# A change to a kernel

A Trainium2 kernel in raw Bass. Each change is traced through the code before it is run; then its result is given, and at the end why.

## The inputs

From the reference program:

~~~python
D_MODEL = 1024
BATCH = 1
SEQ = 512
DEPTH = 1
HEAD_DIM = 64
ATTN_HEADS = 8
ATTN_KV_HEADS = 2
ATTN_GROUP = ATTN_HEADS // ATTN_KV_HEADS
RET_HEADS = 8
ATTN_WIDTH = ATTN_HEADS * HEAD_DIM
KV_WIDTH = ATTN_KV_HEADS * HEAD_DIM
RET_WIDTH = RET_HEADS * HEAD_DIM
MIX_WIDTH = ATTN_WIDTH + RET_WIDTH
IN_PROJ = ATTN_WIDTH + 2 * KV_WIDTH + 4 * RET_WIDTH
WINDOW = 128
BLOCK = 128
RET_CHUNK = 128
ROPE_THETA = 10000.0
D_FF = -(-8 * D_MODEL // (3 * 256)) * 256
EPS = 1e-6
NEG_INF = -1e30
D_FF_2 = 2816
MLSTM_HEADS = 4
MLSTM_DQK = 128
MLSTM_DV = 256
MLSTM_CHUNK = 64
CONV_WIDTH = 4
FOX_HEADS = 16
FOX_DH = 64
FOX_BLOCK = 128
N_MOD = 9
MLSTM_QK = MLSTM_HEADS * MLSTM_DQK
MLSTM_V = MLSTM_HEADS * MLSTM_DV
FOX_W = FOX_HEADS * FOX_DH
MIX_SPLITS = (MLSTM_QK, MLSTM_QK, MLSTM_V, MLSTM_V, MLSTM_HEADS, MLSTM_HEADS, FOX_W, FOX_W, FOX_W, FOX_HEADS, D_MODEL, D_MODEL)
MIX_WIDTH_2 = 2 * MLSTM_QK + 2 * MLSTM_V + 2 * MLSTM_HEADS + 3 * FOX_W + FOX_HEADS + 2 * D_MODEL
def setup_inputs(seed=0):
    out = dict(first_inputs(seed))
    for name, value in second_inputs(seed + 1).items():
        if name != "x":
            out[name + "_2"] = value
    return out
def setup_inputs(seed=0):
    import zlib
    import numpy as np
    out = dict(_drawn_inputs(seed))
    spreads = {}
    factors = {'attn_norm_w': 2.814,
     'q_norm_w': 8.0,
     'k_norm_w': 8.0,
     'attn_sink': 8.0,
     'ret_norm_w': 6.735,
     'ffn_norm_w': 4.19,
     'b_ada_2': 4.579,
     'ffn1_norm_g_2': 8.0,
     'mix_norm_g_2': 8.0,
     'conv_b_2': 64.0,
     'mlstm_norm_g_2': 64.0,
     'fox_q_norm_g_2': 8.0,
     'fox_k_norm_g_2': 8.0,
     'ffn2_norm_g_2': 8.0,
     'conv_w_2': 8.0}
    for name, (base, spread) in spreads.items():
        noise = np.random.default_rng([zlib.crc32(name.encode()), seed]).standard_normal(out[name].shape)
        drawn = base * np.exp(spread * noise) if base else spread * noise
        out[name] = __import__('jax').numpy.asarray(drawn.astype(out[name].dtype))
    for name, factor in factors.items():
        out[name] = (out[name] * factor).astype(out[name].dtype)
    return out
~~~

## The kernel

This version passes the check below. Parts that the changes do not touch are left out, as marked.

~~~python
from contextlib import ExitStack
import numpy as np
import concourse.bass as bass
from concourse import mybir
F32 = mybir.dt.float32
F32R = mybir.dt.float32r
BF16 = mybir.dt.bfloat16
ALU = mybir.AluOpType
ACT = mybir.ActivationFunctionType
AX = mybir.AxisListType
P = 128
S = 512
D = 1024
KC = D // P
NB = S // P
DH = 64
# ... lines 17 to 23 left out
AH = 8
# ... lines 25 to 46 left out
for _name, _count in (("attn_norm", KC), ("ffn_norm", KC), ("ffn1_norm", KC), ("mix_norm", KC), ("ffn2_norm", KC),
                      ("q_norm", 1), ("k_norm", 1), ("ret_norm", RH // 2), ("sink", AH), ("decay_f", RH),
# ... lines 49 to 54 left out
PRIMED = ("act_lo", "ada_acc", "evac0", "evac1", "f_qk", "m_conv", "m_nMd", "m_out", "m_qk", "m_turned", "m_values",
          "m_weighted", "m_gated", "m_normed", "m_y", "mg", "mg_lo", "norm_sum", "probs_scaled", "rope_out", "row_split", "ssum",
          "w_lo", "x_lo", "y_lo", "yb_lo", "z_lo")
def build(nc, x_in, cols_in, const_in, rel_in, w_in, wd_in, ada_in, c_in, gates_in, out):
    ctx = ExitStack()
    with ctx:
# ... lines 61 to 63 left out
        def sem(name):
            if name not in sems:
                sems[name] = ctx.enter_context(nc.semaphore(name))
            return sems[name]
        def primed(count):
            return count + 1
# ... lines 70 to 79 left out
        ident = sb("ident", [P, P])
        ones = sb("ones", [P, P])
        blk = sb("blk", [P, P])
        identb = sb("identb", [P, P], BF16)
        ge = sb("ge", [P, P])
        geb = sb("geb", [P, P], BF16)
        leb = sb("leb", [P, P], BF16)
# ... lines 87 to 122 left out
        qall = sb("qall", [P, AH // 2, S], F32, abs_)
# ... lines 124 to 131 left out
        prob = sb("prob", [P, 2, S], F32, abs_)
# ... lines 133 to 135 left out
        kf = sb("kf", [P, S], F32, abs_)
# ... lines 137 to 194 left out
        mix.close()
        bank = [ctx.enter_context(nc.psum_tensor(f"bank{i}", [P, S], F32)) for i in range(8)]
        proj = bank[0:2]
        def c1(name, i=0, rows=slice(0, P)):
            if isinstance(i, int):
                return col[rows, COL[name] + i:COL[name] + i + 1]
            return col[rows, bass.ds(i + COL[name], 1)]
        def chunk(t, m):
            flat = t[:].rearrange("p c s -> p (c s)") if len(t.shape) == 3 else t
            return flat[:, m * S:m * S + S] if isinstance(m, int) else flat[:, bass.ds(m * S, S)]
        BESIDE = (((0, 0, 7),), ((0, 7, 8), (1, 0, 3), 0, (1, 3, 5)), ((1, 5, 8), (2, 0, 2), 1, (2, 2, 3)), ((2, 3, 6), 2, (2, 6, 8)))
        RET_BESIDE = (((0, 0, 8),), ((1, 0, 6),), ((1, 6, 8), (2, 0, 4)), ((2, 4, 8),))
        QT = 1 + AH // 2
        def keys(b):
            return max(0, b - 1), min(NB - 1, b + 1)
        def halves(e):
            return slice(e * DH, e * DH + DH), slice(DH - e * DH, P - e * DH)
# ... lines 212 to 217 stand in the diff
            if c < KC - 1:
                return "z_used", (r - 1) * (KC - 1) + c + 1
            return ("gates", 1) if r == 3 else ("mm_done", SLAB[FIRST[r]] + 2)
        block = ctx.enter_context(nc.Block())
        @block.sync
        def _(sp):
            for name in PRIMED:
                sp.sem_inc(sem(name), 1)
            def load(n, s, src, width):
                if not isinstance(n, int) or n >= 2:
                    sp.wait_ge(sem("w_lo"), primed(n - 1))
                sp.dma_start(raw[:, s, 0:width], src).then_inc(sem(f"raw_in{s}"), 16)
            def downs_before(n0):
                return sum(N_DOWN for d in ("down0", "down1", "down2") if SLAB[d] < n0)
            def load_wide(i, per, n0, k):
                n = n0 - downs_before(n0) + k
                src = w_in[n] if i is None else w_in[bass.ds(i * per + n, 1)].rearrange("a p n -> (a p) n")
# ... lines 235 to 255 left out
            for dst, at, n in ((blk, P, P), (rot, 2 * P, P), (sin, 5 * P + S, S), (cos, 5 * P, S), (ident, 0, P), (ge, 3 * P, P),
                               (leconst, 4 * P, P)):
                sp.dma_start(dst[:], const_in[:, at:at + n]).then_inc(sem("const_in"), 16)
# ... lines 259 to 297 left out
        def _(pool):
            def low_loop(n0, count, width):
                with pool.Fori(0, count // 2) as i:
                    for s in range(2):
                        pool.wait_ge(sem("w_hi"), i * 2 + (n0 + s + 1))
                        nc.gpsimd.tensor_tensor(wlo[:, s, 0:width], raw[:, s, 0:width], whi[:, s, 0:width].bitcast(F32),
# ... lines 304 to 328 left out
        def _(pe):
            def slab(n, s, b, uses, ih, il, chunks, first=True, last=True, ready=None, part=None):
# ... lines 331 to 335 left out
                for j in range(lo, hi):
# ... lines 337 to 339 left out
                    W = slice(j * P, j * P + P)
                    for a, (w, v) in enumerate(((whi, ih), (whi, il), (wlo, ih))):
                        mm = nc.tensor.matmul(proj[b][:], w[:, s, W], v[:, k, :], start=first and j == 0 and a == 0,
                                              stop=last and j == len(chunks) - 1 and a == 2, skip_group_check=True)
                if hi == len(chunks):
                    mm.then_inc(sem("mm_done"), 1)
# ... lines 346 to 348 left out
            def norm_sum(r):
                pe.wait_ge(sem("ssum"), primed((KC - 1) * (r + 1)))
                nc.tensor.matmul(bank[6][:], ones[:], ssum[:], start=True, stop=False, skip_group_check=True)
            def norm_sum_last(r):
                pe.wait_ge(sem("sq"), KC * (r + 1))
                nc.tensor.matmul(bank[6][:], ones[:], sqn[:, (KC - 1) % 2, :], start=False, stop=True,
                                 skip_group_check=True).then_inc(sem("norm_sum"), 1)
            def unscaled(r, hi, lo, dst, at, j, done, rows=P):
                for k in range(KC):
# ... lines 358 to 365 left out
                    if r > 1:
                        for a, w in enumerate((hi, lo)):
                            nc.tensor.matmul(bank[5][0:rows, at:at + 2], w(k), shs[:, r - 2, k, :], start=k == 0 and a == 0,
                                             stop=k == KC - 1 and a == 1, skip_group_check=True)
                    for a, (w, v) in enumerate(((hi, xh), (hi, xl), (lo, xh))):
                        mm = nc.tensor.matmul(dst, w(k), v[:, k, :], start=k == 0 and a == 0, stop=k == KC - 1 and a == 2,
                                              skip_group_check=True)
                    if k == KC - 1:
                        mm.then_inc(sem(done), 1)
                    elif j == 1:
                        mm.then_inc(sem("z_used"), 1)
            def unscaled_slab(r, s, dst, at, j):
                pe.wait_ge(sem("w_lo"), primed(SLAB[FIRST[r]] + s + 1))
                unscaled(r, lambda k: whi[:, s, k * P:(k + 1) * P], lambda k: wlo[:, s, k * P:(k + 1) * P], dst, at, j, "mm_done")
            def down(run):
                with pe.Fori(0, KC // 2) as i:
                    for s in range(2):
                        for f in range(2):
                            n = i * 4 + (SLAB[f"down{run}"] + 2 * s + f)
                            slab(n, f, s, i + (TILE[f"down{run}"] + s) // 2, acth, actl,
                                 range(f * HALF, f * HALF + HALF), first=f == 0, last=f == 1,
                                 ready=("act_lo", run * FC))
            def transpose_values(src, dst_bank, done):
                for b in range(NB):
                    tr = nc.tensor.transpose(dst_bank[:, b * P:(b + 1) * P], src[:, b * P:(b + 1) * P], ident[:])
                tr.then_inc(sem(done), 1)
            pe.wait_ge(sem("ones"), 1)
            def sums_and_turn(p):
                pe.wait_ge(sem("rope_raw"), p + 1)
# ... lines 395 to 401 stand in the diff
                    pe.wait_ge(sem("probs"), t * 8 + 2 * b)
                elif t == 0:
                    pe.wait_ge(sem("rope_out"), primed(2))
                else:
                    pe.wait_ge(sem("ret_decayed"), t * 2)
# ... lines 407 to 421 stand in the diff
                    pe.wait_ge(sem("pT_copied"), t * 8 + (k - 1))
                else:
                    pe.wait_ge(sem("rope_out"), primed(t * 2 + QT))
                for j in range(window(k) // P):
                    tr = nc.tensor.transpose(bank[5 + k % 2][:, j * P:(j + 1) * P], prob[:, k % 2, j * P:(j + 1) * P], ident[:])
                tr.then_inc(sem("pT_ready"), 1)
            def win_values(t, b):
                lo, hi = keys(b)
                pe.wait_ge(sem("pT_copied"), t * 8 + (2 * b + 2))
                if b == 0:
                    if t > 0:
                        pe.wait_ge(sem("y_lo"), primed(t * 2 - 1))
                        pe.wait_ge(sem("ret_ln"), t)
                    pe.wait_ge(sem("vtok"), t + 1)
                for j in range(hi - lo + 1):
                    for e in range(2):
                        H = slice(e * DH, e * DH + DH)
                        mm = nc.tensor.matmul(bank[7][H, b * P:(b + 1) * P], vtok[:, lo + j, H], pT[:, e, j * P:(j + 1) * P],
                                              start=j == 0, stop=j == hi - lo, skip_group_check=True)
                mm.then_inc(sem("values"), 2)
            def ret_turn(t, j):
                pe.wait_ge(sem(f"evac{j}"), primed(t * 2 + (TILE["ret"] // 2 + 1)))
                if j == 0:
                    pe.wait_ge(sem("rope_out"), primed(t * 2 + QT))
# ... lines 446 to 448 left out
            def ret_keys_turn(t):
                pe.wait_ge(sem("rope_out"), primed(t * 2 + (QT + 2)))
                for b in range(NB):
                    tr = nc.tensor.transpose(bank[5][:, b * P:(b + 1) * P], rkf[:, b * P:(b + 1) * P], ident[:])
                tr.then_inc(sem("ret_kT"), 1)
            def ret_scores():
                for b in range(NB):
                    for e in range(2):
                        H, B = slice(e * DH, e * DH + DH), slice(b * P, (b + 1) * P)
                        mm = nc.tensor.matmul(bank[2 + e][:, B], rkf[H, B], rqf[H, B], start=True, stop=True, skip_group_check=True)
                        if b == NB - 1:
                            mm.then_inc(sem("ret_scores"), 1)
            def ret_states(t):
# ... lines 462 to 464 left out
                for e in range(2):
                    for b in range(NB):
                        mm = nc.tensor.matmul(kv[:, e, :, b], kz[:, b, e, :], rvtok[:, b, e * DH:e * DH + DH], start=True, stop=True,
                                              skip_group_check=True)
                mm.then_inc(sem("ret_kv"), 1)
            def ret_inner(t):
                pe.wait_ge(sem("ret_decayed"), t * 2 + 2)
                for b in range(NB):
                    for e in range(2):
                        H, B = slice(e * DH, e * DH + DH), slice(b * P, (b + 1) * P)
                        nc.tensor.matmul(bank[4][H, B], rvtok[:, b, H], prob[:, e, B], start=b == 0, stop=False, skip_group_check=True)
            def ret_cross(t):
                pe.wait_ge(sem("ret_pads"), 3)
                pe.wait_ge(sem("ret_qx"), t * 4 + 4)
                pe.wait_ge(sem("ret_state"), t * 2 + 2)
                for c in range(NB):
                    for e in range(2):
                        H, C = slice(e * DH, e * DH + DH), slice(c * P, (c + 1) * P)
                        at = 1 + e * NB * DH + c
                        mm = nc.tensor.matmul(bank[4][H, C], rst[:, at:at + NB * (DH - 1) + 1:NB], qx[:, e, C], start=False,
                                              stop=c == NB - 1, skip_group_check=True)
                mm.then_inc(sem("ret_values"), 1)
            def ret_sum(t):
                pe.wait_ge(sem("y_lo"), primed(t * 2 + 1))
                pe.wait_ge(sem("ret_sq"), t + 1)
                nc.tensor.matmul(bank[7][:], blk[:], rsq[:], start=True, stop=True).then_inc(sem("ret_ss"), 1)
            def mixing_step(t, more=True):
# ... lines 492 to 499 stand in the diff
                        wide("ret", t, 4, 1, part=(3, 6))
                    elif b == 0:
                        if t > 0:
                            wide("ret", t, 4, 0, part=(0, 4))
                            ret_sum(t - 1)
                        wide("ret", t, 4, 0, part=(4, KC))
                    else:
                        for j, lo, hi in RET_BESIDE[b]:
# ... lines 508 to 514 stand in the diff
                transpose_values(vraw, bank[4], "vT")
                wide("ret", t, 4, 3, part=(0, 5))
                ret_states(t)
                ret_inner(t)
                if more:
                    win_scores(t + 1, 0)
                wide("ret", t, 4, 3, part=(5, KC))
                ret_cross(t)
            for p in range(N_ATT):
                if p == 0:
                    wide("att", 0, 2, 0, ready=("z_lo", 0), part=(0, KC - 1))
                    norm_sum(0)
                    norm_sum_last(0)
                    wide("att", 0, 2, 0, ready=("z_lo", 0), part=(KC - 1, KC))
                    continue
                wide("att", 0, 2, p, part=(0, KC // 2))
                if p == 1:
                    pe.wait_ge(sem("const_ready"), 1)
                sums_and_turn(p - 1)
                if p == N_ATT - 1:
                    win_scores(0, 0)
# ... lines 536 to 539 left out
            for t in range(AH // 2 - 1):
                mixing_step(t)
            mixing_step(AH // 2 - 1, more=False)
            for s, lo, hi in ((0, 0, 2), (0, 2, KC - 1), (1, 0, KC // 2), (0, KC - 1, KC), (1, KC // 2, KC)):
                if (s, lo) == (0, 2):
                    ret_sum(AH // 2 - 1)
# ... lines 546 to 573 left out
            def mlstm_values(hd, b):
# ... lines 575 to 578 left out
                for j in range(3):
                    w = mv[:, b, j * P:(j + 1) * P] if j < 2 else ones[:]
                    mm = nc.tensor.matmul(bank[5 + j][:, b * P:S], w, sT[:, b % 2, 0:S - b * P], start=b == 0, stop=b == NB - 1,
                                          skip_group_check=True)
                mm.then_inc(sem("m_values"), 1)
            def mlstm_head(hd):
# ... lines 585 to 595 left out
                for b in range(NB):
                    tr = nc.tensor.transpose(bank[6][:, b * MH:(b + 1) * MH], arow[:, b * P:(b + 1) * P], ident[0:MH, 0:MH])
# ... lines 598 to 617 left out
            UA = AH * NB
            def fox_scores(t, tt, b):
                W = (b + 1) * P
# ... lines 621 to 624 left out
                for e in range(2):
                    H = slice(e * DH, e * DH + DH)
                    nc.tensor.matmul(bank[2 + e][:, 0:W], fq[H, tt, b * P:W], fk[H, tt, 0:W], start=True, stop=False,
                                     skip_group_check=True)
                for e in range(2):
                    H = slice(e * DH, e * DH + DH)
                    nc.tensor.matmul(bank[2 + e][:, 0:W], selp[H, tt, :], fsp[H, 0:W], start=False, stop=False,
                                     skip_group_check=True)
                for e in range(2):
                    nc.tensor.matmul(bank[2 + e][:, W - P:W], identb[:], leb[:], start=False, stop=True,
                                     skip_group_check=True).then_inc(sem("scores"), 1)
            def fox_turn(t, k):
# ... lines 637 to 639 left out
                for j in range(b + 1):
                    tr = nc.tensor.transpose(bank[5 + k % 2][:, j * P:(j + 1) * P], fprob[:, k % 2, j * P:(j + 1) * P], ident[:])
                tr.then_inc(sem("pT_ready"), 1)
            def fox_values(t, b):
# ... lines 644 to 647 left out
                for j in range(b + 1):
                    for e in range(2):
                        H = slice(e * DH, e * DH + DH)
                        mm = nc.tensor.matmul(bank[7][H, b * P:(b + 1) * P], fv[:, j, H], fpT[:, e, j * P:(j + 1) * P],
                                              start=j == 0, stop=j == b, skip_group_check=True)
                mm.then_inc(sem("values"), 2)
# ... lines 654 to 661 left out
            def fox_pair(i, tt, more=True):
                t = i * 2 + tt
                s = 3 * tt + 3
                for b in range(NB):
# ... lines 666 to 671 left out
                    for part in BESIDE[b]:
                        if isinstance(part, tuple):
                            j, lo, hi = part
                            if more:
# ... lines 676 to 679 left out
                        elif more and part < 2:
                            fox_sums(t + 1, i, s + part, part)
                        elif more:
# ... lines 683 to 696 left out
            fox_pair(FH // 4 - 1, 1, more=False)
# ... lines 698 to 709 left out
        def _(act):
            def split(i, per, n0, k, width):
# ... lines 712 to 715 left out
                nc.scalar.activation(whi[:, s, 0:width], raw[:, s, 0:width], ACT.Copy).then_inc(sem("w_hi"), 1)
            def width(name):
                return DC if name.startswith("down") else WC
            def steps(name, per, count, body, after=None, i0=0):
                def ahead_in(i, last):
                    def ahead(k):
                        if last and k >= per - 2:
                            if after:
                                split(0, 2, SLAB[after], k - (per - 2), width(after))
                        else:
                            split(i, per, SLAB[name] + i0 * per + 2, k, width(name))
# ... lines 727 to 736 left out
            def inverse_root(name, i, src, dst, width):
                nc.scalar.activation(dst, src, ACT.Ln, scale=1.0 / width, bias=epsc[:]).then_inc(sem(name + "_ln"), 1)
                act.wait_ge(sem(name + "_ln"), i + 1)
                nc.scalar.activation(dst, dst, ACT.Exp, scale=-0.5).then_inc(sem(name + "_rstd"), 1)
            def z_high(r, m, weight):
                nc.scalar.activation(chunk(xh, m), chunk(h, m), ACT.Identity, scale=weight(m)).then_inc(sem("z_hi"), 1)
            def norm(r, shift=None, splits={}):
                act.wait_ge(sem("norm_sum"), primed(r + 1))
                inverse_root("norm", r, bank[6][:], rstd[:], D)
                for c in range(KC):
# ... lines 747 to 755 left out
                    nc.scalar.activation(xh[:, c, :], tmp[c % 3], ACT.Identity, bias=sh).then_inc(sem("x_hi"), 1)
            act.preload_act_table_set("natural_log_exp_and_others")
            act.wait_ge(sem("ones"), 1)
            def attn_weight(m):
                return c1("attn_norm", m)
# ... lines 761 to 769 left out
            act.wait_ge(sem("norm_sum"), primed(1))
            inverse_root("norm", 0, bank[6][:], rstd[:], D)
            def rope_tile(p):
                act.wait_ge(sem(f"evac{p % 2}"), primed(p // 2 + 1))
                act.wait_ge(sem("rope_out"), primed(max(p - 1, 0)))
                nc.scalar.activation(rsq[:], pT[:, p % 2, :], ACT.Square)
                nc.scalar.activation(rraw[:, p % 2, :], pT[:, p % 2, :], ACT.Identity,
                                     scale=c1("q_norm" if p else "k_norm")).then_inc(sem("rope_raw"), 1)
                split(0, 2, 0, p + 2, WC)
            def rope_roots(p):
                act.wait_ge(sem("rope_ss"), p + 1)
                if p > 0:
                    act.wait_ge(sem("rope_out"), primed(p))
                inverse_root("rope", p, bank[5][:], rr[:], DH)
            def win_exps(t, k):
                e = k % 2
                act.wait_ge(sem("negmax"), t * 8 + (k + 1))
# ... lines 787 to 794 stand in the diff
                if k >= 2:
                    act.wait_ge(sem("values"), t * 8 + (k - 1))
                nc.scalar.activation(pT[:, k % 2, 0:window(k)], bank[5 + k % 2][:, 0:window(k)],
                                     ACT.Copy).then_inc(sem("pT_copied"), 1)
            def ret_bands(t):
                act.wait_ge(sem("decay_log"), t * 4 + 4)
                nc.scalar.activation(band[:], band[:], ACT.Exp).then_inc(sem("decay"), 1)
            def ret_query_decays(t):
                for d in range(2):
                    at = (t * 2 + d) * P
                    nc.scalar.activation(xi[:, at:at + P], rel[:, (2 + d) * P:(3 + d) * P], ACT.Exp,
                                         scale=lgp[:, d * 4 + t:d * 4 + t + 1]).then_inc(sem("ret_consts"), 1)
            def ret_key_decays():
                for d in range(2):
                    H = slice(d * DH, d * DH + DH)
                    nc.scalar.activation(zeta[:, d * RH:(d + 1) * RH], lg[:, d * RH:(d + 1) * RH], ACT.Exp,
                                         scale=rel[:, 4 * P + d:4 * P + d + 1]).then_inc(sem("ret_consts"), 1)
                    nc.scalar.activation(gam[H, :], lg[H, d * RH:(d + 1) * RH], ACT.Exp, scale=float(P)).then_inc(sem("ret_consts"), 1)
# ... lines 813 to 815 left out
            def mixing_step(t, more=True, tail=True):
# ... lines 817 to 835 left out
                if more:
# ... lines 837 to 862 left out
            with act.Fori(0, AH // 2 - 2) as i:
                mixing_step(i + 1)
            mixing_step(AH // 2 - 1, more=False)
            ret_roots(AH // 2 - 1)
# ... lines 867 to 895 left out
            def ff_first(run):
                n = SLAB[f"ff{run}"]
                act.wait_ge(sem("evac0"), primed(TILE[f"ff{run}"] // 2 + 1))
                if run > 0:
                    act.wait_ge(sem("z_bias"), (0, 1, 5)[run])
                    nc.scalar.activation(gsil[:, 0, :], aprod[:, 1, :], ACT.Silu, bias=fb[:, 0:1]).then_inc(sem("ff_sil"), 1)
# ... lines 902 to 920 left out
            def scale_of(r):
                if r == 1:
                    return lambda m: c1("ffn_norm", m)
# ... lines 924 to 935 left out
            nc.scalar.activation(zg[:], zt[:], ACT.Identity, bias=fb[0:96, 2:3]).then_inc(sem("gates_out"), 1)
            nc.scalar.activation(zi[:], zt[64:64 + MH, :], ACT.Identity, bias=fb[64:64 + MH, 2:3]).then_inc(sem("gates_out"), 1)
            act.wait_ge(sem("g_abs"), 1)
            nc.scalar.activation(zt[0:48, :], zt[0:48, :], ACT.Exp, scale=-1.0).then_inc(sem("g_exp"), 1)
            act.wait_ge(sem("g_exp"), 1)
            nc.scalar.activation(zt[0:48, :], zt[0:48, :], ACT.Ln, bias=ones[0:48, 0:1]).then_inc(sem("g_ln"), 1)
            def place_rows(dst, at):
                for j in range(3):
                    nc.scalar.activation(dst[32 * j:32 * j + MH, :], gsp[at:at + MH, j, :], ACT.Copy).then_inc(sem("m_rows"), 1)
            def conv_tile(hd, j, i, s):
                matmuls(i * 6 + (SLAB["mlstm"] + s + 1))
                act.wait_ge(sem("m_conv"), primed(hd * 2))
                nc.scalar.activation(qz[:, j, CONV - 1:], proj[j][:], ACT.Identity,
                                     bias=c1("b_mlstm", i * 6 + s)).then_inc(sem(f"evac{j}"), 1)
                split(i, 6, SLAB["mlstm"], s + 2, WC)
            def mlstm_weight(hd, b):
                act.wait_ge(sem("m_weighted"), primed(hd * NB + max(b - 1, 0)))
                a = acol[:, bass.ds(hd + b * MH, 1)]
                if b < NB - 1:
                    nc.scalar.activation(Dm[:, b % 2, P:S - b * P], nM[:, (b + 1) * P:S], ACT.Exp, bias=a)
                nc.scalar.activation(Dm[:, b % 2, 0:P], nMd[:, b * P:(b + 1) * P], ACT.Exp, bias=a).then_inc(sem("m_D"), 1)
            def mlstm_head(hd, more=True, first=False):
                n = SLAB["mlstm"]
                for j in range(2):
                    matmuls(hd * 6 + (n + j + 3))
                    act.wait_ge(sem("m_turned"), primed(hd * 2))
                    nc.scalar.activation(mvT[:, j, :], proj[j][:], ACT.Identity,
                                         bias=c1("b_mlstm", hd * 6 + (j + 2))).then_inc(sem(f"evac{j}"), 1)
# ... lines 964 to 977 left out
                nc.scalar.activation(so[:, 0, :], proj[0][:], ACT.Identity,
                                     bias=c1("b_mlstm", hd * 6 + 4)).then_inc(sem("evac0"), 1)
# ... lines 980 to 991 left out
                nc.scalar.activation(emm[:], bank[5][:], ACT.Exp).then_inc(sem("m_emm"), 1)
# ... lines 993 to 997 left out
                nc.scalar.activation(so[:, 1, :], proj[1][:], ACT.Identity,
                                     bias=c1("b_mlstm", hd * 6 + 5)).then_inc(sem("evac1"), 1)
# ... lines 1000 to 1007 left out
                if more:
# ... lines 1009 to 1016 left out
                if more:
# ... lines 1018 to 1023 left out
            def fox_tile(p, i, s, j, later=False):
                matmuls(i * 6 + (SLAB["fox"] + s + 1))
                act.wait_ge(sem("f_qk"), primed(p * 2))
                bias = c1("b_fox", i * 6 + s)
                nc.scalar.activation(fsq[:, j, :], proj[s % 2][:], ACT.Square, bias=bias)
                nc.scalar.activation(fraw[:, j, :], proj[s % 2][:], ACT.Identity, bias=bias).then_inc(sem(f"evac{s % 2}"), 1)
# ... lines 1030 to 1036 left out
            mlstm_head(MH - 1, more=False)
            UA = AH * NB
            def fox_exps(t, k):
                W = (k // 2 + 1) * P
                act.wait_ge(sem("negmax"), t * 8 + (UA + k + 1))
                act.wait_ge(sem("pT_ready"), t * 8 + (UA + k - 1))
                st = stat[:, k % 2, :]
                nc.scalar.activation(fprob[:, k % 2, 0:W], bank[2 + k % 2][:, 0:W], ACT.Exp, bias=st[:, 1:2],
                                     accum_out=st[:, 2:3]).then_inc(sem("probs"), 1)
            def fox_copy(t, k):
                W = (k // 2 + 1) * P
                act.wait_ge(sem("pT_ready"), t * 8 + (UA + k + 1))
                act.wait_ge(sem("values"), t * 8 + (UA + k - 1))
                nc.scalar.activation(fpT[:, k % 2, 0:W], bank[5 + k % 2][:, 0:W], ACT.Copy).then_inc(sem("pT_copied"), 1)
            def fox_values(i, s):
                matmuls(i * 6 + (SLAB["fox"] + s + 1))
                nc.scalar.activation(fvraw[:], proj[s % 2][:], ACT.Identity,
                                     bias=c1("b_fox", i * 6 + s)).then_inc(sem(f"evac{s % 2}"), 1)
            def fox_roots(p, j):
                act.wait_ge(sem("f_ss"), p * 2 + (j + 1))
                nc.scalar.activation(frs[:, j, :], bank[4][:], ACT.Ln, scale=1.0 / DH, bias=epsc[:]).then_inc(sem("f_ln"), 1)
                act.wait_ge(sem("f_ln"), p * 2 + (j + 1))
                nc.scalar.activation(frs[:, j, :], frs[:, j, :], ACT.Exp, scale=-0.5).then_inc(sem("f_rstd"), 1)
            def merge_tile(j):
# ... lines 1061 to 1063 left out
                else:
                    nc.scalar.activation(sg[:, j // 2, :], proj[0][:], ACT.Identity,
                                         bias=c1("b_merge", j // 2)).then_inc(sem("evac0"), 1)
                split(0, 4, SLAB["merge"], j + 2, WC)
            def fox_pair(i, tt, more=True):
                t = i * 2 + tt
                s = 3 * tt + 3
                for b in range(NB):
# ... lines 1072 to 1076 left out
                    if b == 1 and more:
# ... lines 1078 to 1081 left out
                    if not more and b > 0:
                        merge_tile(b - 1)
                    if more and b == 1:
                        split(i, 6, SLAB["fox"], s + 2, WC)
                        fox_roots(t + 1, 0)
                    if more and b == 2:
                        fox_tile(t + 1, i, s + 1, 1)
                        fox_roots(t + 1, 1)
                if more:
# ... lines 1091 to 1095 left out
                if more:
# ... lines 1097 to 1107 left out
            fox_pair(FH // 4 - 1, 1, more=False)
# ... lines 1109 to 1111 left out
            def merge_step(i, ahead):
                n = SLAB["merge"] + 4
                for j in range(2):
                    matmuls(i * 4 + (n + 2 * j + 1))
                    act.wait_ge(sem("evac1"), primed(i * 2 + (TILE["merge"] // 2 + j + 1)))
                    nc.scalar.activation(sg[:, j, :], proj[0][:], ACT.Sigmoid,
                                         bias=c1("b_merge", i * 2 + (j + 2))).then_inc(sem("evac0"), 1)
# ... lines 1119 to 1135 left out
        def _(dve):
# ... lines 1137 to 1151 left out
            def norm(r, weight, shift=None, beside=None):
# ... lines 1153 to 1171 left out
                for c in range(KC):
# ... lines 1173 to 1175 left out
                    if c == 3 and r == 3:
                        beside()
# ... lines 1178 to 1187 left out
            for c in range(KC):
                z_low(0, c, lambda m: c1("attn_norm", m))
# ... lines 1190 to 1194 left out
            V.tensor_scalar(c1("q_norm"), c1("q_norm"), DH ** -0.5, None, ALU.mult).then_inc(sem("q_scale"), 1)
# ... lines 1196 to 1206 left out
            V.tensor_copy(identb[:], ident[:])
            V.tensor_copy(geb[:], ge[:])
            V.tensor_copy(leb[:], leconst[:]).then_inc(sem("const_ready"), 1)
            def rope_part(p, slot, turned, part):
                if part == 0:
                    dve.wait_ge(sem("rope_rot"), p + 1)
                    dve.wait_ge(sem("rope_out"), primed(p))
# ... lines 1214 to 1216 left out
            def normed_rope(p, dst):
# ... lines 1218 to 1223 left out
                V.tensor_tensor(dst, rt[:, 0, :], rr[:], ALU.mult).then_inc(sem("rope_out"), 1)
            def ret_rope(t, j, part):
# ... lines 1226 to 1228 left out
                else:
                    dve.wait_ge(sem("rope_part"), p * 2 + 2)
                    V.tensor_tensor((rqf, rkf)[j][:], rt[:, 0, :], rt[:, 1, :], ALU.add).then_inc(sem("rope_out"), 1)
# ... lines 1232 to 1238 left out
            def ret_queries(t):
                dve.wait_ge(sem("rope_out"), primed(t * 2 + (QT + 1)))
                for e in range(2):
                    H = slice(e * DH, e * DH + DH)
                    for d in range(2):
                        at = xi[:, bass.ds(t * (2 * P) + d * P, P)][H].unsqueeze(1).to_broadcast([DH, NB - 1, P])
                        C = slice((1 - d) * P, (NB - d) * P)
                        V.tensor_tensor(qx[d * DH:d * DH + DH, e, C].rearrange("p (b n) -> p b n", b=NB - 1),
                                        rqf[H, C].rearrange("p (b n) -> p b n", b=NB - 1), at, ALU.mult).then_inc(sem("ret_qx"), 1)
            def ret_keys(t):
                dve.wait_ge(sem("ret_kT"), t + 1)
                for d in range(2):
                    z = zeta[:, bass.ds(t * 2 + d * RH, 2)].unsqueeze(1).unsqueeze(3).to_broadcast([P, NB, 2, DH])
                    V.tensor_tensor(kz[:, :, :, d * DH:d * DH + DH], bank[5][:].rearrange("p (b e n) -> p b e n", b=NB, e=2), z,
                                    ALU.mult).then_inc(sem("ret_kz"), 1)
            def ret_decayed(t, e):
                dve.wait_ge(sem("ret_scores"), t * 2 + (e + 1))
                D = band[:, e * P:(e + 1) * P].unsqueeze(1).to_broadcast([P, NB, P])
                V.tensor_tensor(prob[:, e, :].rearrange("p (b n) -> p b n", b=NB), bank[2 + e][:].rearrange("p (b n) -> p b n", b=NB),
                                D, ALU.mult).then_inc(sem("ret_decayed"), 1)
            def ret_scans(t):
                dve.wait_ge(sem("ret_pads"), 3)
                dve.wait_ge(sem("ret_g"), t * 2 + 2)
                dve.wait_ge(sem("ret_kv"), t + 1)
                F, B = slice(0, DH), slice(DH, P)
# ... lines 1264 to 1279 stand in the diff
                dve.wait_ge(sem("probs"), t * 8 + (k + 1))
                V.reciprocal(st[:, 5:6], st[:, 2:3]).then_inc(sem("rden"), 1)
                dve.wait_ge(sem("rden"), t * 8 + (k + 1))
                V.tensor_scalar(prob[:, k % 2, 0:W], prob[:, k % 2, 0:W], st[:, 5:6], None,
                                ALU.mult).then_inc(sem("probs_scaled"), 1)
            def ret_decay_logs(t):
                bands = [band[:, e * P:(e + 1) * P] for e in range(2)]
                for e in range(2):
                    V.tensor_scalar(bands[e], rel[:, 0:P], lg[:, bass.ds(t * 2 + e, 1)], None,
                                    ALU.mult).then_inc(sem("decay_log"), 1)
                for e in range(2):
                    at = slice(e * NB * DH, (e + 1) * NB * DH)
                    V.tensor_scalar(gpat[:, at], rel[:, 4 * P + 2 + at.start:4 * P + 2 + at.stop], gam[:, bass.ds(t * 2 + e, 1)], None,
                                    ALU.mult).then_inc(sem("ret_g"), 1)
                for e in range(2):
                    dve.wait_ge(sem("decay_log"), t * 4 + 2)
                    V.scalar_tensor_tensor(bands[e], rel[:, P:2 * P], lg[:, bass.ds(t * 2 + (RH + e), 1)], bands[e], ALU.mult,
                                           ALU.add).then_inc(sem("decay_log"), 1)
            def ret_gated(t):
# ... lines 1299 to 1301 left out
                V.scalar_tensor_tensor(ry[:], ry[:], c1("ret_norm", t), rsil[:], ALU.mult, ALU.mult).then_inc(sem("ret_y"), 1)
# ... lines 1303 to 1308 left out
            def mixing_step(t, more=True, tail=True):
# ... lines 1310 to 1316 left out
                        ret_tile(t, 0)
                    if b + 1 < NB:
                        win_maxima(t, 2 * b + 2)
                        win_maxima(t, 2 * b + 3)
                    if b == 0:
                        ret_decay_logs(t)
                    if b == 1 and tail:
                        ret_out(t - 1)
                    if b == 2:
                        for part in range(3):
                            ret_rope(t, 0, part)
                        ret_tile(t, 1)
                ret_queries(t)
                for part in range(3):
                    ret_rope(t, 1, part)
                ret_tile(t, 2)
                ret_keys(t)
# ... lines 1334 to 1339 stand in the diff
                if more:
                    win_maxima(t + 1, 0)
                    win_maxima(t + 1, 1)
                    win_scale(t + 1, 0)
                    win_scale(t + 1, 1)
                ret_tile(t, 3)
            dve.wait_ge(sem("lg"), 2)
            for e in range(2):
# ... lines 1348 to 1353 stand in the diff
                    win_maxima(0, 1)
                    win_scale(0, 0)
                normed_rope(p, qall[:, p - 1, :] if p else kf[:])
                att_scaled(p + 1)
                if p == QT - 1:
                    win_scale(0, 1)
            V.memset(rst[:], 0.0).then_inc(sem("ret_pads"), 1)
            V.memset(qx[0:DH, :, 0:P], 0.0).then_inc(sem("ret_pads"), 1)
            V.memset(qx[DH:P, :, S - P:S], 0.0).then_inc(sem("ret_pads"), 1)
            dve.wait_ge(sem("rel_in"), 16)
            dve.wait_ge(sem("ret_consts"), 12)
            mixing_step(0, tail=False)
            with dve.Fori(0, AH // 2 - 2) as i:
                mixing_step(i + 1)
            mixing_step(AH // 2 - 1, more=False)
            ret_gated(AH // 2 - 1)
            ret_out(AH // 2 - 1)
            def scale_of(r):
                if r == 1:
                    return lambda m: c1("ffn_norm", m)
# ... lines 1374 to 1399 left out
            def shift_column(at, dst, rows=slice(0, P)):
                V.tensor_reduce(fb[rows, dst:dst + 1], bank[5][rows, at:at + 2], AX.X, ALU.add).then_inc(sem("z_bias"), 1)
# ... lines 1402 to 1421 left out
            def ada_part(i, r0, s):
                dve.wait_ge(sem(f"ada_in{s % 2}"), i * 32 + ((r0 + s) // 2 * 16 + 16))
                W = adaw[:, s % 2, :]
                V.scalar_tensor_tensor(W, W, 1.0, crow[:], ALU.mult, ALU.mult,
# ... lines 1426 to 1437 left out
            def modulations(r0, r1, v0, v1):
                at = slice(3 * r0 * KC, 3 * r1 * KC)
                V.tensor_tensor(modc[:, at], modc[:, at], col[:, COL["b_ada"] + at.start:COL["b_ada"] + at.stop],
# ... lines 1441 to 1456 left out
            norm(1, lambda c: c1("ffn_norm", c))
# ... lines 1458 to 1490 left out
            def gates_scaled():
# ... lines 1492 to 1496 left out
                V.tensor_tensor(fb[R, 2:3], fb[R, 2:3], c1("b_gates", rows=R), ALU.add).then_inc(sem("g_bias"), 1)
            norm(3, lambda c: scl[:, KC + c:KC + c + 1], shift=3, beside=gates_scaled)
# ... lines 1499 to 1502 left out
            V.tensor_scalar(qz[:, 0, CONV - 1:], qz[:, 0, CONV - 1:], fb[:, 3:4], c1("b_mlstm"), ALU.add,
# ... lines 1504 to 1531 left out
            for g in range(MH):
                V.tensor_scalar(sel[:, g, :], ones[0:96, :], c1("sel", g, rows=slice(0, 96)), None,
                                ALU.mult).then_inc(sem("sel_ready"), 1)
            def convolve(hd):
                for j in range(2):
                    dve.wait_ge(sem(f"evac{j}"), primed(hd * 3 + (TILE["mlstm"] // 2 + 1)))
                    dve.wait_ge(sem("m_qk"), primed(hd * 2))
                    cw = lambda tap: c1("conv_w", hd * (2 * CONV) + (j * CONV + tap))
                    V.tensor_scalar(cv[:, j, :], qz[:, j, 0:S], cw(0), c1("conv_b", hd * 2 + j), ALU.mult,
# ... lines 1541 to 1545 left out
            def mlstm_head(hd, more=True):
# ... lines 1547 to 1550 left out
                for b in range(NB):
                    W = S - b * P
# ... lines 1553 to 1555 left out
                    V.scalar_tensor_tensor(sT[:, b % 2, 0:W], bank[2 + b % 2][:, 0:W], DQK ** -0.5, Dm[:, b % 2, 0:W], ALU.mult,
# ... lines 1557 to 1571 left out
                for j in range(2):
                    V.scalar_tensor_tensor(hn[:, j, :], hm[:, j, :], c1("mlstm_norm", hd * 2 + j), hrs[:], ALU.mult,
# ... lines 1574 to 1578 left out
                if more:
# ... lines 1580 to 1590 left out
            for at in (0, 64):
                V.tensor_tensor(fsp[at:at + 16, :], fg, fsp[32:48, :].bitcast(F32), ALU.subtract).then_inc(sem("f_rows"), 1)
            with dve.Fori(0, MH - 1) as hd:
                mlstm_head(hd)
            mlstm_head(MH - 1, more=False)
            UA = AH * NB
            def fox_maxima(t, k):
                maxima(t * 8 + UA, k, (k // 2 + 1) * P)
            def fox_scale(t, k):
                st = stat[:, k % 2, :]
                W = (k // 2 + 1) * P
                dve.wait_ge(sem("probs"), t * 8 + (UA + k + 1))
                V.reciprocal(st[:, 5:6], st[:, 2:3]).then_inc(sem("rden"), 1)
                dve.wait_ge(sem("rden"), t * 8 + (UA + k + 1))
                V.tensor_scalar(fprob[:, k % 2, 0:W], fprob[:, k % 2, 0:W], st[:, 5:6], None,
                                ALU.mult).then_inc(sem("probs_scaled"), 1)
            def fox_normed(p, par, j):
                dve.wait_ge(sem("f_rstd"), p * 2 + (j + 1))
                V.scalar_tensor_tensor((fq, fk)[j][:, par, :], fraw[:, j, :], c1(("fox_q", "fox_k")[j], p), frs[:, j, :], ALU.mult,
                                       ALU.mult).then_inc(sem("f_qk"), 1)
            def fox_selector(p, par):
                V.tensor_scalar(selp[:, par, :], ones[:], c1("selp", p), None, ALU.mult).then_inc(sem("f_sel"), 1)
            def fox_pair(i, tt, more=True):
                t = i * 2 + tt
                for b in range(NB):
# ... lines 1616 to 1618 left out
                    if more and b > 1:
# ... lines 1620 to 1623 left out
                if more:
# ... lines 1625 to 1643 left out
            fox_pair(FH // 4 - 1, 1, more=False)
# ... lines 1645 to 1669 left out
def constants():
    p = np.arange(P)
    ident = np.eye(P, dtype=np.float32)
# ... lines 1673 to 1683 left out
    const = np.concatenate([ident, blk, rot, ge, le, np.cos(ang), np.sin(ang)], 1).astype(np.float32)
# ... lines 1685 to 1698 left out
def kernel(**inputs):
# ... lines 1700 to 1710 left out
    pair = [np.r_[t * DH:(t + 1) * DH, (t + 4) * DH:(t + 5) * DH] for t in range(AH // 2)]
    kv0 = AH * DH
# ... lines 1713 to 1716 left out
    order = np.concatenate([c for t in range(AH // 2) for c in (pair[t], np.arange(AH * DH + t * P, AH * DH + (t + 1) * P))])
# ... lines 1718 to 1736 left out
    for at, c in gate_rows:
        gw[:, at:at + c.stop - c.start] = w_mix[:, c]
        gb[at:at + c.stop - c.start, 0] = b_mix[c]
# ... lines 1740 to 1767 left out
~~~

## The check

Each version is built for the chip and then run in the instruction-level simulator with its race detector on. The run must end, and the outputs must be finite and agree with the reference within bounds. A version can fail by a data race, a semaphore race, a deadlock, NaN or inf, wrong values, a read of memory that it has not written, or a refusal by the build. The simulator fills memory that was never written with NaN and refuses most reads of bytes that still belong to an earlier tile. The race detector takes semaphore waits and drains, with what follows from them, as order. Queue order serves between TensorE's matmuls and transposes, except in the row-tile case below; on another engine it does not order a compute instruction's write after an earlier compute instruction's read, whatever the distance. It also counts as data races, when nothing orders them, two engines on one PSUM bank and 32-partition quadrant, reads included; two matmuls from different row tiles of one tiling mode into one bank and quadrant; and two Pool instructions in which different Q7 cores both read or both write the same 16 partitions, the cores being counted from each operand's start partition. A wait on an engine's compute instruction covers its earlier compute instructions. Most reads of SBUF or PSUM bytes last written under another tensor's name are refused, padding included.

## Change 1, to the kernel above

~~~diff
--- before.py
+++ after.py
@@ -212,6 +212,7 @@
         def window(k):
             lo, hi = keys(k // 2)
             return (hi - lo + 1) * P
+        SINK = 3 * P
         FIRST = {1: "ff0", 2: "ff1", 3: "mlstm", 4: "ff2"}
         NORM = (1, 2, 4)
         def chunk_free(r, c):
@@ -395,7 +396,7 @@
                 pe.wait_ge(sem("rope_out"), primed(p))
                 nc.tensor.matmul(bank[5][:], blk[:], rsq[:], start=True, stop=True).then_inc(sem("rope_ss"), 1)
                 nc.tensor.matmul(bank[6][:], rot[:], rraw[:, p % 2, :], start=True, stop=True).then_inc(sem("rope_rot"), 1)
-            def win_scores(t, b):
+            def win_scores(t, b, beside=lambda: None):
                 lo, hi = keys(b)
                 W = window(2 * b)
                 if b > 0:
@@ -407,15 +408,17 @@
                 C = slice(lo * P, (hi + 1) * P)
                 for e in range(2):
                     H = slice(e * DH, e * DH + DH)
-                    nc.tensor.matmul(bank[2 + e][:, 0:W], qall[H, t, b * P:(b + 1) * P], kf[H, C], start=True, stop=False, skip_group_check=True)
+                    nc.tensor.matmul(bank[2 + e][:, SINK - W:SINK], qall[H, t, b * P:(b + 1) * P], kf[H, C], start=True, stop=False,
+                                     skip_group_check=True)
+                beside()
                 for e in range(2):
                     dst = bank[2 + e]
                     if b > 0:
-                        nc.tensor.matmul(dst[:, 0:P], identb[:], geb[:], start=False, stop=b == NB - 1, skip_group_check=True)
+                        mm = nc.tensor.matmul(dst[:, SINK - W:SINK - W + P], identb[:], geb[:], start=False, stop=b == NB - 1,
+                                              skip_group_check=True)
                     if b < NB - 1:
-                        nc.tensor.matmul(dst[:, W - P:W], identb[:], leb[:], start=False, stop=True, skip_group_check=True)
-                    nc.tensor.matmul(dst[:, W:W + 1], ident[:], c1("sink", t + e * (AH // 2)), start=True, stop=True,
-                                     skip_group_check=True).then_inc(sem("scores"), 1)
+                        mm = nc.tensor.matmul(dst[:, SINK - P:SINK], identb[:], leb[:], start=False, stop=True, skip_group_check=True)
+                    mm.then_inc(sem("scores"), 1)
             def win_turn(t, k):
                 pe.wait_ge(sem("probs_scaled"), primed(t * 8 + (k + 1)))
                 if k >= 2:
@@ -492,8 +495,12 @@
                 for b in range(NB):
                     win_turn(t, 2 * b)
                     win_turn(t, 2 * b + 1)
-                    if b + 1 < NB:
-                        win_scores(t, b + 1)
+                    if b == 0:
+                        win_scores(t, 1)
+                    elif b + 1 < NB:
+                        win_scores(t, b + 1, beside=lambda: win_values(t, b - 1))
+                    else:
+                        win_values(t, NB - 2)
                     if b == 1:
                         wide("ret", t, 4, 1, part=(0, 3))
                         ret_turn(t, 0)
@@ -508,7 +515,7 @@
                             wide("ret", t, 4, j, part=(lo, hi))
                     if b == 2:
                         ret_turn(t, 1)
-                    win_values(t, b)
+                win_values(t, NB - 1)
                 ret_keys_turn(t)
                 ret_scores()
                 pe.wait_ge(sem("evac0"), primed(t * 2 + (TILE["ret"] // 2 + 2)))
@@ -787,8 +794,8 @@
                 if k >= 2:
                     act.wait_ge(sem("pT_ready"), t * 8 + (k - 1))
                 st = stat[:, e, :]
-                W = window(k) + 1
-                nc.scalar.activation(prob[:, e, 0:W], bank[2 + e][:, 0:W], ACT.Exp, bias=st[:, 1:2],
+                W = window(k)
+                nc.scalar.activation(prob[:, e, 0:W + 1], bank[2 + e][:, SINK - W:SINK + 1], ACT.Exp, bias=st[:, 1:2],
                                      accum_out=st[:, 2:3]).then_inc(sem("probs"), 1)
             def win_copy(t, k):
                 act.wait_ge(sem("pT_ready"), t * 8 + (k + 1))
@@ -1264,16 +1271,20 @@
                 V.tensor_tensor_scan(rst[F, 2:S + 2], gpat[F, :], bank[6][F, :], 0.0, ALU.mult, ALU.add).then_inc(sem("ret_state"), 1)
                 V.tensor_tensor_scan(rst[B, S - 1::-1], gpat[B, ::-1], bank[6][B, ::-1], 0.0, ALU.mult,
                                      ALU.add).then_inc(sem("ret_state"), 1)
-            def maxima(u, k, width):
+            def sinks(t):
+                for e in range(2):
+                    V.tensor_copy(bank[2 + e][:, SINK:SINK + 1], c1("sink", t + e * (AH // 2))).then_inc(sem("sink"), 1)
+            def maxima(u, k, width, at=0):
                 st = stat[:, k % 2, :]
                 dve.wait_ge(sem("scores"), u + (k + 1))
                 if not isinstance(u, int) or u + k > 0:
                     dve.wait_ge(sem("probs_scaled"), primed(u + (k - 1)))
-                V.tensor_reduce(st[:, 0:1], bank[2 + k % 2][:, 0:width], AX.X, ALU.max).then_inc(sem("rowmax"), 1)
+                V.tensor_reduce(st[:, 0:1], bank[2 + k % 2][:, at:at + width], AX.X, ALU.max).then_inc(sem("rowmax"), 1)
                 dve.wait_ge(sem("rowmax"), u + (k + 1))
                 V.tensor_scalar(st[:, 1:2], st[:, 0:1], -1.0, None, ALU.mult).then_inc(sem("negmax"), 1)
             def win_maxima(t, k):
-                maxima(t * 8, k, window(k) + 1)
+                dve.wait_ge(sem("sink"), t * 2 + 2)
+                maxima(t * 8, k, window(k) + 1, at=SINK - window(k))
             def win_scale(t, k):
                 st = stat[:, k % 2, :]
                 W = window(k)
@@ -1334,6 +1345,9 @@
                 dve.wait_ge(sem("decay"), t + 1)
                 for e in range(2):
                     ret_decayed(t, e)
+                if more:
+                    dve.wait_ge(sem("ret_decayed"), t * 2 + 2)
+                    sinks(t + 1)
                 dve.wait_ge(sem("y_hi"), t + 1)
                 V.tensor_tensor(chunk(yl, t * 2), bank[7][:], chunk(yh, t * 2).bitcast(F32), ALU.subtract).then_inc(sem("y_lo"), 1)
                 ret_scans(t)
@@ -1348,6 +1362,7 @@
                 H = slice(e * DH, e * DH + DH)
                 V.tensor_copy(lgp[H, :].rearrange("p (d t) -> p d t", d=2), lg[H, :].rearrange("p (d t e) -> p d t e", d=2, e=2)[:, :, :, e]
                               ).then_inc(sem("lgp"), 1)
+            sinks(0)
             for p in range(QT):
                 if p == QT - 1:
                     win_maxima(0, 0)
~~~

### Trace

1. The hunks in order.
 - `SINK = 3 * P` = 384 is a fixed column of banks 2 and 3.
 - `win_scores` gains `beside`. Scores go to `[SINK-W:SINK]`, masks move with them, the sink matmul is gone, and `scores` is incremented by the last mask matmul.
 - PE `mixing_step`: `win_values` runs one block later, inside `win_scores` or before the `wide` parts (bank 7, `pT_copied`, `values`).
 - `win_exps` reads `bank[2+e][:, SINK-W:SINK+1]` into `prob[:, e, 0:W+1]`.
 - DVE gets `sinks(t)`, which writes column 384 of banks 2 and 3 and increments `sink`. `maxima` gets `at`, and `win_maxima` waits on `sink`.
 - DVE calls `sinks(t + 1)` after `ret_decayed`.
 - DVE calls `sinks(0)` before the rope loop.

2. Columns and widths. `keys` gives (0,1), (0,2), (1,3), (2,3), so W = 256, 384, 384, 256. Scores land at 128:384, 0:384, 0:384, 128:384. The low mask is at `SINK-W`, 128 wide; the high mask is at 256:384. For b=0 only leb runs, and for b=3 only geb runs, at 128:256. Both cases assign `mm`. The maxima read 257 or 385 columns ending at 384, and the exps read the same columns. `prob` has 512 columns, and its sink value at W matches the old layout. The values are in place.

3. Does a score matmul with `start=True` spoil column 384? On the PSUM page of the Trainium skill, the flag clears bits over the bank and leaves data that the matmul does not write. No window matmul writes column 384, so the DVE value survives from b=0 to b=3. Masks add where the scores have set the bits. `ret_scores` writes all 512 columns of both banks, which is why a rewrite per t is needed.

4. Operand legality: `V.tensor_copy` of a [128,1] F32 SBUF column into F32 PSUM is a 4-byte write and is legal. The `sink` count is 2 per t; `t * 2 + 2` is 2 at t=0 and 4 at t=1, which matches. The wait is on DVE's own earlier copies, so the reduce reads finished data. ACT waits on `negmax`, a later DVE instruction, which covers the sink copy too.

5. Can the postponed values deadlock? With t=0:
 - b=0: turns 0 and 1, then scores(1) with no beside.
 - b=1: turns 2 and 3 wait `pT_copied` 1 and 2. Then scores(2) puts its row matmuls first and runs values(0), waiting `pT_copied` 2, met by copies 0 and 1.
 - b=2: turn 4 wants `pT_copied` 3, that is copy 2. Copy 2 wants `values` >= 1, given by values(0). Turn 5 wants copy 3. Scores(3) with values(1) wants 4.
 - b=3: turns 6 and 7 want copies 4 and 5, which want `values` >= 3 and 4, given by values(1). Then values(2) runs, and values(3) after the loop wants 8; copies 6 and 7 want 5 and 6, given by values(2).
 The ACT loop order around lines 817 to 835 is left out. Copies 0 and 1 need only turns 0 and 1, and the exps beside them need scores(1), which has no beside, so no printed line closes a cycle.

6. Bank 7 at t=1: `ret_sum(0)` is issued at b=0 and overwrites bank 7. values(0) now comes at b=1, later than before and with the same waits: `y_lo` >= primed(1), `ret_ln` >= 1, `vtok` >= 2. The real `y_lo` increment needed is the one from DVE step 0, which is available. Nothing there waits on itself. The interleaved matmuls go to bank 7, so they leave the bits of banks 2 and 3 alone between scores and masks.

7. The first sink write: is `sinks(0)` ordered with `win_scores(0, 0)`? PE waits `sem("rope_out"), primed(2)` = 3: the priming one plus two from `normed_rope` for p=0 and p=1. Both come later on DVE than `sinks(0)`, and a wait on an engine's compute instruction covers its earlier compute instructions. PE's first score write to bank 2 is therefore after the copies. Whether anything used banks 2 and 3 before that lies partly in left-out lines.

8. The next sink write, trip t=0. The DVE lines:
 `ret_decayed(t, e)` twice, reaching `ret_decayed` = 2;
 `dve.wait_ge(sem("ret_decayed"), t * 2 + 2)`, value 2;
 `sinks(1)`, writing banks 2 and 3 and incrementing only `sink`;
 then the wait on `y_hi` and the `y_lo` subtraction.
 PE's lines: `ret_states(0)`, `ret_inner(0)` with `pe.wait_ge(sem("ret_decayed"), 2)`, then `win_scores(1, 0)`, whose wait for b=0, t=1 is `pe.wait_ge(sem("ret_decayed"), t * 2)`, again 2. Its matmuls write `bank[2][:, 128:384]` and `bank[3][:, 128:384]`.

9. Does anything put the sink copies before those matmuls? The value 2 comes from the second `ret_decayed` multiplication, which precedes the copies on DVE, so it says nothing of them. No printed PE line waits on `sink`; its only wait is DVE's in `win_maxima`. Instructions that DVE issues after `sinks(1)` are the `y_lo` subtraction, `ret_scans(0)`, and the maxima. PE's waits on `ret_state` stand in `ret_cross(0)`, which is issued after `win_scores(1, 0)`. Its `y_lo` waits come in step 1. `ret_states` has left-out waits at 462 to 464, but its operands `kz` and `rvtok` are made before the decays or by other engines. The `wide("ret", 0, 4, 3, part=(0, 5))` call sits before `ret_states`; its hidden waits would concern `w_lo` and the earlier evacuation of its projection bank.

10. Does the opposite order hold, with PE's matmuls before the copies? DVE waits only for `ret_decayed`, its own semaphore, before `sinks(1)`. It waits for nothing from `win_scores(1, 0)` until `scores` in the maxima. Neither direction is ordered.

11. Do the disjoint columns excuse it? Column 384 and columns 128:384 share no bytes, but both are in bank 2 (and bank 3) on all four quadrants. The Trainium skill's PSUM page makes TensorE writes and VectorE writes in one bank and quadrant a collision whatever the columns, and the check counts the same. In the old version the sink was a PE matmul, so queue order served; moving it to DVE needed a wait on PE, which is missing. Trips t=1 and t=2 repeat it with values 4 and 6.

12. Weighing. Arithmetic, legality, semaphore counts and the shifted values all close. The pair `sinks(t + 1)` on DVE against `win_scores(t + 1, 0)` on PE is unordered at the first mixing step, before any value could be wrong, since the bytes are disjoint. The forecast is a data race reported as a PSUM bank conflict on bank 2 or 3. The remaining doubt is a left-out wait on PE that happens to cover the copies.

Verdict before the run: it fails with a data race (chance of passing: 6 in 100).

### Result

The version failed with a data race.

~~~text
PsumBankConflict: PSUM bank conflict (core 0): PE WRITE(bank2) and the earlier DVE WRITE(bank2) both use PSUM bank 2, partitions 0-31, and nothing orders them: the earlier instruction is DVE instruction #114 and engine PE is only synchronized with DVE instructions through #113.
Prior Instruction I-7341 : DVE TensorCopy wait:S[ret_decayed]>=2 out=[dt.float32@bank2_set+384:[[512, 128], [1, 1]]] in=[dt.float32@col_set+47:[[283, 128], [1, 1]]]  update:S[sink]++1
Current Instruction I-1073 :  PE Matmult wait:S[ret_decayed]>=2 out=[dt.float32@bank2_set+128:[[512, 128], [1, 256]]] in=[dt.float32@kf_set:[[512, 64], [1, 256]], dt.float32@qall_set+512:[[2048, 64], [1, 128]]] start_tensor_calc=True stop_tensor_calc=False tile_size=(64, 128) tile_position=(0, 0) 
~~~

## Trying a fix

Steps 8 to 11 found this fault. I-7341, DVE #114, is the e = 0 copy of `sinks(1)` at bank2 +384; I-1073 is the score matmul of `win_scores(1, 0)` at +128. `ret_decayed` >= 2 stops at #113. PE needs `sink` >= `t * 2 + 2`, covering both banks.

~~~diff
--- before.py
+++ after.py
@@ -405,5 +405,5 @@
                     pe.wait_ge(sem("rope_out"), primed(2))
                 else:
-                    pe.wait_ge(sem("ret_decayed"), t * 2)
+                    pe.wait_ge(sem("sink"), t * 2 + 2)
                 C = slice(lo * P, (hi + 1) * P)
                 for e in range(2):
~~~

For t = 1, 2, 3 PE now waits for `sink` 4, 6, 8, reached by both copies of `sinks(t)`. Those follow the decay multiplications on DVE, so the replaced order remains, and they need nothing from the waiting scores, so no cycle forms. `win_scores(0, 0)` stays covered by `rope_out`. The run already passed step 0 with postponed values; the remaining risk is their bank 7 order or a left-out wait in steps 1 to 3. Chance of passing: 88 in 100.

The patched version passed the check.

The run confirms that the wait on `sink` orders the copies before the scores in steps 1 to 3, and that the postponed `win_values` calls pass with it; the patched version was not run on a chip. The patch cures the fault. It gives up no part of the change and only the overlap of the copies with the next scores, which was the fault. `win_scores(0, 0)` needs no mend, since `rope_out` covers `sinks(0)`.

## Why change 1 failed

The rule, from the check's statement and the PSUM page of the Trainium skill, is that two engines may not use one bank and quadrant unordered, even on disjoint columns. Before the change the sink was a TensorE matmul in the queue of the scores, and the `ret_decayed` wait covered DVE's last use of the banks.

A chip is at risk if the accesses overlap: the PSUM page reports `PSUM_COLLISION`, status 1004, and mostly dropped VectorE writes. For TensorE against a VectorE write it has this from one host. This kernel on a chip: not run.

The trace in hindsight. Step 9 decided it, and steps 8, 10 and 11 hold with it. Step 9 rested partly on the left-out lines of `ret_states`; the message settles that doubt, since PE was synchronized only through DVE #113. Its list of what DVE issues after `sinks(1)` omits `win_scale(1, 0)`, `win_scale(1, 1)` and `ret_tile(0, 3)`; these follow the maxima, which wait for the scores in question, so they cannot put the copies before them. Step 1 is too wide where it says that `win_values` runs one block later: `win_values(t, NB - 1)` keeps its place before `ret_keys_turn(t)`. Step 5 left the ACT loop open, and step 7 left open earlier use of banks 2 and 3. The patched version keeps the moved `win_values` calls and `sinks(0)`, so both are settled for the simulator.

To carry over. When a write into a shared PSUM bank moves from TensorE to VectorE, check that the new write is ordered after the last TensorE write to that bank and quadrant and before the next one, by a direct wait or through a chain of waits, even where the columns are disjoint. For the second of these, a TensorE wait on a semaphore incremented by the new write, or by a later compute instruction of its engine, is enough.
